# A change to a kernel

A Trainium2 kernel in raw Bass. Each change is traced through the code before it is run; then its result is given, and at the end why.

## The inputs

From the reference program:

~~~python
D_MODEL = 1024
BATCH = 1
SEQ = 512
DEPTH = 2
DEC_BATCH = 8
DEC_SEQ = 8
PAST_LEN = 4096
PAGE_SIZE = 128
N_EVEN = (DEPTH + 1) // 2
N_ODD = DEPTH // 2
HALF = D_MODEL // 2
MLSTM_HEADS = 4
MLSTM_HD = HALF // MLSTM_HEADS
RWKV_HD = 64
RWKV_HEADS = HALF // RWKV_HD
RWKV_W_LORA = 64
RWKV_A_LORA = 64
RWKV_G_LORA = 128
GLA_HEADS = 4
GLA_DK = HALF // 2 // GLA_HEADS
GLA_DV = HALF // GLA_HEADS
GLA_QK = GLA_HEADS * GLA_DK
GLA_GATE_RANK = 16
GLA_TAU = 16.0
S5_CH = HALF
S5_GROUP = 16
S5_GROUPS = S5_CH // S5_GROUP
S5_P = 64
D_FF = ((8 * D_MODEL // 3 + 255) // 256) * 256
CONV_W = 3
CHUNK = 64
EPS = 1e-6
RWKV_LN_EPS = 64e-5
M_INIT = -1e30
MLSTM_COLS = 4 * HALF + 2 * MLSTM_HEADS
RWKV_COLS = 3 * HALF + RWKV_W_LORA + RWKV_A_LORA + RWKV_G_LORA
EVEN_COLS = MLSTM_COLS + RWKV_COLS
GLA_COLS = 2 * GLA_QK + 2 * HALF + GLA_GATE_RANK
ODD_COLS = GLA_COLS + S5_CH
kernel_name = 'hybrid_mlstm_rwkv7_gla_s5_step'
~~~

The reference program's inputs, by name, type and shape:

~~~text
x_prompt: float32 [1, 512, 1024]
x_sample: float32 [8, 8, 1024]
state_mlstm_C: float32 [1, 8, 4, 128, 128]
state_mlstm_n: float32 [1, 8, 4, 128]
state_mlstm_m: float32 [1, 8, 4]
state_rwkv_S: float32 [1, 8, 8, 64, 64]
state_rwkv_shift: float32 [1, 8, 1792]
state_gla_S: float32 [1, 8, 4, 64, 128]
state_s5_re: float32 [1, 8, 32, 64]
state_s5_im: float32 [1, 8, 32, 64]
state_ffn_conv: float32 [2, 8, 2, 5632]
norm_mix: float32 [2, 1024]
norm_ffn: float32 [2, 1024]
norm_final: float32 [1024]
e_w_in: float32 [1, 1024, 3848]
e_b_if: float32 [1, 8]
e_mu: float32 [1, 1792]
e_w0: float32 [1, 512]
e_w_up: float32 [1, 64, 512]
e_a0: float32 [1, 512]
e_a_up: float32 [1, 64, 512]
e_g_up: float32 [1, 128, 512]
e_k_k: float32 [1, 512]
e_k_a: float32 [1, 512]
e_r_k: float32 [1, 512]
e_ln_m_g: float32 [1, 512]
e_ln_r_g: float32 [1, 512]
e_ln_r_b: float32 [1, 512]
e_w_out: float32 [1, 1024, 1024]
o_w_in: float32 [1, 1024, 2064]
o_a_up: float32 [1, 16, 256]
o_a_b: float32 [1, 256]
o_ln_g: float32 [1, 512]
o_lam_re: float32 [1, 32, 64]
o_lam_im: float32 [1, 32, 64]
o_log_step: float32 [1, 32]
o_b_re: float32 [1, 32, 64, 16]
o_b_im: float32 [1, 32, 64, 16]
o_c_re: float32 [1, 32, 16, 64]
o_c_im: float32 [1, 32, 16, 64]
o_d: float32 [1, 512]
o_w_glu: float32 [1, 512, 512]
o_w_out: float32 [1, 1024, 1024]
f_w_up: float32 [2, 1024, 5632]
f_conv_w: float32 [2, 3, 5632]
f_conv_b: float32 [2, 5632]
f_w_down: float32 [2, 2816, 1024]
~~~

## The kernel

This version passes the check below. Parts that the changes do not touch are left out, as marked.

~~~python
from contextlib import ExitStack
import numpy as np
import concourse.bass as bass
from concourse import mybir
from concourse.alu_op_type import AluOpType as ALU
F32 = mybir.dt.float32
ACT = mybir.ActivationFunctionType
AX = mybir.AxisListType
P = 128
D_MODEL, SEQ, DEC_BATCH, DEC_SEQ = 1024, 512, 8, 8
HALF = D_MODEL // 2
NSAMP = DEC_BATCH * DEC_SEQ
T = SEQ + NSAMP
TH = T // 2
KT = D_MODEL // P
D_FF = ((8 * D_MODEL // 3 + 255) // 256) * 256
FT = D_FF // P
# ... lines 18 to 21 left out
L = 128
LR = 64
NCH = SEQ // L
NCR = SEQ // LR
SG, SC, SP = 32, 16, 64
BL = 8
NB = T // BL
NBP = SEQ // BL
GRANK, GLA_TAU = 16, 16.0
# ... lines 31 to 37 left out
E_TILES = 30
O_TILES = 16
ADDS = ("e_out", "down0", "o_out", "down1")
# ... lines 41 to 46 stand in the diff
                  ("o_in", O_TILES), ("o_out", 8), ("ffn1", 2 * FT), ("down1", 8)):
    USE[_name] = _u
# ... lines 49 to 51 left out
for _name, _n in (("norm_mix", 16), ("norm_ffn", 16), ("norm_final", 8), ("mu", 14), ("w0", 4), ("a0", 4),
                  ("k_k", 4), ("k_a", 4), ("r_k", 4), ("ln_m_g", 4), ("ln_r_g", 4), ("ln_r_b", 4),
                  ("a_b", 2), ("o_ln_g", 4), ("o_d", 4), ("sgn", 1), ("b_if", 1)):
# ... lines 55 to 61 left out
for _name, _n in (("ident", 128), ("ones", 128), ("headones", 128), ("scan128", T), ("scan64", T),
                  ("mneg", 128), ("mneg_s", 64), ("gla", GLEV * 128), ("gla_s", 4 * 64),
                  ("rk", 5 * 64), ("rk_s", 5 * 64), ("seq", 8), ("idpair", 64), ("sel", 4 * 128)):
# ... lines 65 to 79 left out
    s, tt = i[:, None], i[None]
# ... lines 81 to 99 left out
class Chain:
    def __init__(self, eng, sem):
        self.eng, self.sem, self.n, self.i, self.per = eng, sem, 0, None, 0
    def __call__(self, ins):
        ins.then_inc(self.sem, 1)
        self.n += 1
        if self.i is None:
# ... lines 107 to 116 stand in the diff
    ctx = ExitStack()
# ... lines 118 to 123 stand in the diff
            def __init__(self):
                self.made = {}
            def __call__(self, name):
                if name not in self.made:
                    self.made[name] = sem(name)
# ... lines 129 to 137 stand in the diff
        ext = sb("ext", P, 2, 2 + SEQ + 10 * DEC_BATCH)
# ... lines 139 to 154 stand in the diff
            return v.rearrange(f"p ({' '.join(names)}) -> p {' '.join(names)}", **dict(zip(names[1:], shape[1:])))
# ... lines 156 to 161 left out
        ident, ones, headones = c_("ident", 128), c_("ones", 128), c_("headones", 128)
        sel = c_("sel", 512, 4).rearrange("p (h n) -> p h n", h=4)
        seqmask = c_("seq", 8)
        def tt(eng, out, a, b, op):
            return eng.tensor_tensor(out, a, b, op)
        def stt(out, a, s, b, op0, op1):
            return nc.vector.scalar_tensor_tensor(out=out, in0=a, scalar=s, in1=b, op0=op0, op1=op1)
        def bc(v, axis, n):
            v = v.unsqueeze(axis)
            shape = list(v.shape)
            shape[axis] = n
# ... lines 173 to 178 stand in the diff
        lora = at(W0, 2, 512)
        wif = at(W0 + 1024, KT, 36)
# ... lines 181 to 185 left out
        W2 = W1 + 8 * T
# ... lines 187 to 201 left out
        wlm = at(W4 + 128, 4, 8)
# ... lines 203 to 209 stand in the diff
        rkp = at(W1, 4, T)
# ... lines 211 to 214 left out
        PF = at(X0 + 1536, 2, 4, 64)
# ... lines 216 to 222 left out
        UVm = dring[:, 0:4096].rearrange("p (a q j n) -> p a q j n", a=2, q=4, j=8)
        actv = at(0, FT, T)
# ... lines 225 to 234 stand in the diff
        def all_free(eng, name, n):
            for s in range(2):
                eng.wait_ge(FREE[s], (USE[name] + n) // 2 + 1)
# ... lines 238 to 240 left out
        wad = at(10048, KT, GRANK)
# ... lines 242 to 263 left out
        ZZ = at(21504, 2, SG, NB)
# ... lines 265 to 268 left out
        gt = at(24064, SG, SC)
# ... lines 270 to 276 stand in the diff
        x0st = dring[:, 0:256].rearrange("p (g j) -> p g j", g=SG)
        x0sw = dring[:, 4352:4608].rearrange("p (g j) -> p g j", g=SG)
        SO = dring[:, 4608:4896].rearrange("p (g j) -> p g j", g=SG)
        st1 = dring[:, 4896:5152].rearrange("p (g j) -> p g j", g=SG)
        st2 = dring[:, 5152:5408].rearrange("p (g j) -> p g j", g=SG)
        tab = sqf[:, 0:768].rearrange("p (k g) -> p k g", g=SG)
        cur = sqf[:, 768:960].rearrange("p (a k g) -> p a k g", a=2, k=3)
# ... lines 284 to 292 left out
        def odd_sp(sp, stream, out):
# ... lines 294 to 297 left out
            sp.wait_ge(S("proj_done"), USE["o_in"] + O_TILES)
# ... lines 299 to 302 left out
            sp.dma_start(o["sG"], SSg).then_inc(S("sG_written"), 16)
            sp.wait_ge(S("ycat"), 12)
# ... lines 305 to 311 stand in the diff
                         up.rearrange("p a s b -> p a (s b)")).then_inc(S("u_scratched"), 16)
# ... lines 313 to 318 left out
            sp.wait_ge(S("s5_kc"), 8)
# ... lines 320 to 325 stand in the diff
            yv = y_scr.rearrange("(g c) t b -> t c g b", c=SC)
            for t in range(BL):
                sp.dma_start(yv[t], Yb[SC * t:SC * t + SC]).then_inc(S("y_scratched"), 16)
# ... lines 329 to 345 stand in the diff
            pool.wait_ge(S("s5_lam"), 1)
            neg = v_("sgn")
            chain(G.tensor_scalar(Gy[:, :, 0, :], BC4[:, 2], neg, -1.0, ALU.mult, ALU.mult))
            chain(G.tensor_scalar(gsw[:, 0], BC4[:, 3], neg, None, ALU.mult))
            for k in range(BL):
                g, sw, nsw = Gy[:, :, k, :], gsw[:, k % 2], gsw[:, (k + 1) % 2]
                r, i = bc(lr, 2, SC), bc(lis, 2, SC)
                chain(tt(G, Gy[:, :, k + 1, :], g, r, ALU.mult))
                chain(tt(G, gt, sw, i, ALU.mult))
                chain(tt(G, Gy[:, :, k + 1, :], Gy[:, :, k + 1, :], gt, ALU.subtract))
                chain(tt(G, nsw, sw, r, ALU.mult))
                chain(tt(G, gt, g, i, ALU.mult))
                tt(G, nsw, nsw, gt, ALU.add).then_inc(S("s5_g"), 1)
# ... lines 359 to 372 stand in the diff
                    last = mm(PP[2 + t][:, a, 0:TH], aup[:, t * P:(t + 1) * P], adown[:, a * TH:(a + 1) * TH])
# ... lines 374 to 377 left out
            for c in range(NCH + 1):
                n, c0 = (L, L * c) if c < NCH else (NSAMP, SEQ)
# ... lines 380 to 453 left out
            for b in range(8):
                if b >= 2:
                    pe.wait_ge(S("s5_zc"), b - 1)
                for e in range(4):
# ... lines 458 to 464 stand in the diff
                for e in range(4):
# ... lines 466 to 471 left out
            pe.wait_ge(S("glu_in"), 16)
            for m in range(4):
                for a in range(2):
                    for k in range(4):
# ... lines 476 to 485 stand in the diff
            evac("o_in", 2, 6, ACT.Copy, zo[:, 2:8, :])
            evac("o_in", 8, 4, ACT.Silu, zo[:, 8:12, :])
# ... lines 488 to 504 left out
            for c in range(NCH + 1):
                n, c0 = (L, L * c) if c < NCH else (NSAMP, SEQ)
# ... lines 507 to 516 left out
                act.sem_inc(S("hn_src"), 1)
# ... lines 518 to 524 stand in the diff
            A(t_c, t_c, ACT.Sin).then_inc(S("s5_trig"), 1)
            for b in range(8):
                act.wait_ge(S("s5_ft"), b + 1)
                A(FZT[:, 4 * b:4 * b + 4, :].rearrange("p a b -> p (a b)"), bank(b % 2), ACT.Copy).then_inc(
# ... lines 529 to 534 left out
            for b in range(8):
                act.wait_ge(S("s5_z"), b + 1)
                A(ZZ[:, 0, 4 * b:4 * b + 4, :].rearrange("p a b -> p (a b)"), bank(4 + b % 2)[:, 0:4 * NB],
                  ACT.Copy).then_inc(S("s5_zc"), 1)
            for b in range(8):
                act.wait_ge(S("s5_y"), b + 1)
                A(Yb[:, 4 * b:4 * b + 4, :].rearrange("p a b -> p (a b)"), bank(6 + b % 2)[:, 0:4 * NB],
                  ACT.Copy).then_inc(S("s5_yc"), 1)
# ... lines 543 to 545 left out
# ... lines 546 to 553 stand in the diff
                la, b_ = LA[:, t, :], BC[:, t, :]
                chain(stt(la, la, 0.0, b_, ALU.min, ALU.subtract))
# ... lines 556 to 626 left out
            for t in range(2):
# ... lines 628 to 630 left out
                tt(V, s4, s4, PP[t][:, :, :], ALU.add).then_inc(S("gs_st"), 1)
            head_norm("gn", zo[:, 0:4, :], LAX, GDV, mean=False)
            dve.wait_ge(S("sG_written"), 16)
            for h in range(4):
                stt(hT[:, h, :], zo[:, h, :], v_("o_ln_g", h), zo[:, 8 + h, :], ALU.mult,
                    ALU.mult).then_inc(S("ycat"), 1)
            dve.wait_ge(S("ycat"), 12)
# ... lines 638 to 644 stand in the diff
# ... lines 645 to 651 left out
                if shift:
# ... lines 653 to 659 stand in the diff
# ... lines 660 to 710 left out
            with dve.Fori(0, NBP // 2) as i:
                chain.loop(i, 8)
                for e in range(2):
                    z = ZZ[:, :, :, bass.ds(2 * i + e, 1)].rearrange("p k g a -> p k (g a)")
# ... lines 715 to 727 stand in the diff
# ... lines 728 to 731 left out
# ... lines 732 to 750 stand in the diff
                sp.dma_start(o[name], src).then_inc(S("out_written"), 16)
            sp.dma_start(cst[:], d["consts"]).then_inc(S("consts_in"), 16)
# ... lines 753 to 755 left out
            sp.dma_start(wif, d["w_if"]).then_inc(S("e_small_in"), 16)
# ... lines 757 to 773 left out
            sp.dma_start(o["sC"], Csf).then_inc(S("sC_written"), 16)
# ... lines 775 to 778 left out
            sp.wait_ge(S("rs_st"), 1)
# ... lines 780 to 786 stand in the diff
            if do_odd:
                odd_sp(sp, stream, out)
# ... lines 789 to 814 stand in the diff
                for k in range(KT):
                    pe.wait_ge(S("sq_ready"), 8 * n + k + 1)
# ... lines 817 to 844 stand in the diff
# ... lines 845 to 853 left out
            def mlstm():
# ... lines 855 to 870 left out
                for c in range(NCH + 1):
                    n, c0 = (L, L * c) if c < NCH else (NSAMP, SEQ)
# ... lines 873 to 928 left out
            def rwkv():
# ... lines 930 to 1088 left out
                for p in range(RP):
                    pe.wait_ge(S("rw_bonusc"), p + 1)
                    for a in range(2):
                        last = mm(PP[p][:, a, 0:TH], lora[:, 1, p * P:(p + 1) * P], zr[:, 13, a * TH:(a + 1) * TH])
# ... lines 1093 to 1118 stand in the diff
        def _(act):
            A = nc.scalar.activation
            chain = Chain(act, S("act_chain"))
            def norm(n):
                for k in range(KT):
                    if n == 0:
                        act.wait_ge(S("x_in"), 16 * KT)
                    else:
                        act.wait_ge(FREE[k % 2], USE[ADDS[n - 1]] // 2 + k // 2 + 2)
                    if 8 * n + k >= 2:
                        act.wait_ge(S("sq_used"), 8 * n + k - 1)
# ... lines 1130 to 1135 stand in the diff
                        act.wait_ge(S("proj_done"), 2 * i + (USE[name] + j0 + s + 1))
                        out = dst[:, bass.ds(2 * i + s, 1), :].rearrange("p a n -> p (a n)")
                        A(halves(out), pair(s), func, scale=scale).then_inc(FREE[s], 1)
            def to_ext(s, lead):
                e = ext[:, s, :]
                A(e[:, lead:lead + TH], PP[s][:, 0, 0:TH], ACT.Copy)
                A(e[:, lead + TH:lead + SEQ], PP[s][:, 1, 0:SEQ - TH], ACT.Copy)
                samp = e[:, lead + SEQ:lead + SEQ + (8 + lead) * 8].rearrange("p (j n) -> p j n", j=8)
                return A(samp[:, :, lead:lead + 8],
                         PP[s][:, 1, SEQ - TH:TH].rearrange("p (j n) -> p j n", j=8), ACT.Copy)
            def head_norm(nm, src, sqs, n, eps, mean=True):
                for h in range(4):
                    act.wait_ge(S("hn_xc" if mean else "hn_src"), HN[nm] + h + 1)
                    A(sqs[:, h, :], src[:, h, :], ACT.Square).then_inc(S("hn_sq"), 1)
                for h in range(4):
                    act.wait_ge(S("hn_var"), HN[nm] + h + 1)
# ... lines 1152 to 1165 stand in the diff
            chain(A(halves(r_f), PP[2][32:36, :, 0:TH], ACT.Identity, bias=v_("b_if", rows=4, r0=32)))
# ... lines 1167 to 1182 left out
            for c in range(NCH + 1):
                n, c0 = (L, L * c) if c < NCH else (NSAMP, SEQ)
# ... lines 1185 to 1231 left out
            for c in range(NCR + 1):
                if c >= 2:
                    act.wait_ge(S("rk_s"), c - 1)
                for q in range(2):
                    act.wait_ge(S("rk_tok"), 2 * c + q + 1)
                    A(tok[:, c % 2, 2 * q:2 * q + 2, :, :].rearrange("p a b c -> p (a b c)"), bank(4)[:, 0:384],
                      ACT.Copy).then_inc(S("rk_tokc"), 1)
# ... lines 1239 to 1242 left out
            r1_copy(NCR)
# ... lines 1244 to 1254 stand in the diff
        def _(dve):
            V = nc.vector
            chain = Chain(dve, S("dve_chain"))
            def norm(n, vname, k0, out=None):
                dve.wait_ge(S("rms_sqrt"), n + 1)
                chain(V.reciprocal(rstd[:, :], rstd[:, :]))
# ... lines 1261 to 1266 stand in the diff
                        dve.wait_ge(S("proj_done"), 2 * i + (USE[name] + s + 1))
                        x = xT[:, bass.ds(2 * i + s, 1), :].rearrange("p a n -> p (a n)")
                        tt(V, halves(x), pair(s), halves(x), ALU.add).then_inc(FREE[s], 1)
            def head_norm(nm, src, sqs, n, mean=True):
# ... lines 1271 to 1275 left out
                for h in range(4):
# ... lines 1277 to 1288 stand in the diff
                        samp = e[:, 2 + SEQ:2 + SEQ + 80].rearrange("p (j n) -> p j n", j=8)
                        par = convp[:, l, :].rearrange("p (t s k) -> p t s k", s=2, k=4)[
                            :, bass.ds(i, 1), s, :].rearrange("p a k -> p (a k)")
                        cin = convin.rearrange("p (t s) k -> p t s k", s=2)[:, bass.ds(i, 1), s, :].rearrange(
                            "p a k -> p (a k)").rearrange("p (j n) -> p j n", j=8)
                        cout = convout.rearrange("p (t s) k -> p t s k", s=2)[:, bass.ds(i, 1), s, :].rearrange(
                            "p a k -> p (a k)")
                        chain(V.tensor_copy(samp[:, :, 0:2], cin))
                        c = cv[:, s, :]
                        cs = c[:, SEQ:T].rearrange("p (j n) -> p j n", j=8)
                        V.tensor_scalar(c[:, 0:SEQ], e[:, 0:SEQ], par[:, 0:1], par[:, 3:4], ALU.mult, ALU.add)
                        chain(V.tensor_scalar(cs, samp[:, :, 0:8], par[:, 0:1], par[:, 3:4], ALU.mult, ALU.add))
                        for k in (1, 2):
                            stt(c[:, 0:SEQ], e[:, k:k + SEQ], par[:, k:k + 1], c[:, 0:SEQ], ALU.mult, ALU.add)
                            ins = stt(cs, samp[:, :, k:k + 8], par[:, k:k + 1], cs, ALU.mult, ALU.add)
                            if k == 1 or s == 0:
                                chain(ins)
                            else:
                                ins.then_inc(S("gate_conv"), 1)
                        V.tensor_copy(cout[:, 0:2], e[:, SEQ:SEQ + 2])
                        V.tensor_copy(cout[:, 2:18].rearrange("p (j n) -> p j n", j=8),
                                      samp[:, :, 8:10]).then_inc(S(f"ext_free{s}"), 1)
# ... lines 1311 to 1317 stand in the diff
                chain(V.tensor_tensor_scan(r_B, c_("scan128", T, 4), r_f, 0.0, ALU.mult, ALU.add))
                dve.wait_ge(S("e_small_in"), 80)
# ... lines 1320 to 1375 left out
            def mlstm():
# ... lines 1377 to 1386 left out
                for c in range(NCH + 1):
                    n, c0 = (L, L * c) if c < NCH else (NSAMP, SEQ)
# ... lines 1389 to 1475 left out
            def rwkv():
# ... lines 1477 to 1485 left out
                def level(c, k):
                    top = 5 if c < NCR else 2
                    for q in range(2):
# ... lines 1489 to 1494 left out
                        else:
                            dst = new[:, :, 1, :] if k < top else PF[:, c % 2, 2 * q:2 * q + 2, :]
# ... lines 1497 to 1537 left out
                for p in range(RP):
                    dve.wait_ge(S("rw_gate"), p + 1)
                    tt(V, halves(hT[:, 4 + p, :]), halves(yr[:, p, :]), pair(p), ALU.mult).then_inc(S("ycat"), 1)
            sq_tmp = sq
            for s in range(2):
                dve.sem_inc(FREE[s], 1)
            dve.wait_ge(S("vec_in"), 16)
# ... lines 1545 to 1562 stand in the diff
def _tiles(w):
# ... lines 1564 to 1569 left out
def host_arrays(x_prompt, x_sample, state_mlstm_C, state_mlstm_n, state_mlstm_m, state_rwkv_S, state_rwkv_shift,
# ... lines 1571 to 1585 left out
    wif = np.zeros((D_MODEL, 36), np.float32)
    wif[:, 0:4], wif[:, 32:36] = w[:, m4:m4 + 4], w[:, m4 + 4:m4 + 8]
    d["w_if"] = wif.reshape(KT, P, 36).transpose(1, 0, 2)
    d["w_down"] = np.concatenate([_tiles(a) for a in f_w_down])
# ... lines 1590 to 1661 left out
    return tuple(np.ascontiguousarray(a) for a in out)
~~~

## The check

Each version is built for the chip and then run in the instruction-level simulator with its race detector on. The run must end, and the outputs must be finite and agree with the reference within bounds. A version can fail by a data race, a semaphore race, a deadlock, NaN or inf, wrong values, a read of memory that it has not written, or a refusal by the build. The simulator fills memory that was never written with NaN and refuses most reads of bytes that still belong to an earlier tile.

## Change 1, to the kernel above

~~~diff
--- before.py
+++ after.py
@@ -41,6 +41,17 @@
 RUNS = {"e_in": (0, E_TILES), "e_out": (30, 8), "ffn0": (38, 2 * FT),
         "o_in": (38 + 2 * FT, O_TILES), "o_out": (54 + 2 * FT, 8), "ffn1": (62 + 2 * FT, 2 * FT)}
 W_TILES = 62 + 4 * FT
+DCH = ((0, 8), (8, 7), (15, 7))
+CHUNK0 = {}
+_u = 0
+for _name, _n in (("e_in", E_TILES), ("e_out", 8), ("ffn0", 2 * FT), ("down0", 24),
+                  ("o_in", O_TILES), ("o_out", 8), ("ffn1", 2 * FT), ("down1", 24)):
+    CHUNK0[_name] = _u
+    _u += _n
+SPLIT = {"e_in": 0, "e_out": 1, "ffn0": 2, "o_in": 3, "o_out": 4, "ffn1": 5}
+NEXT = {"e_in": "e_out", "e_out": "ffn0", "ffn0": "down0", "down0": "o_in", "o_in": "o_out", "o_out": "ffn1",
+        "ffn1": "down1", "down1": None}
+AHEAD = FT - KT
 USE = {}
 _u = 0
 for _name, _n in (("e_in", E_TILES), ("e_out", 8), ("ffn0", 2 * FT), ("down0", 8),
@@ -107,10 +118,12 @@
             self.eng.wait_ge(self.sem, self.n)
         else:
             self.eng.wait_ge(self.sem, self.i * self.per + self.n)
-    def loop(self, i, per):
+    def loop(self, i, per, first=0):
         self.i, self.per, self.start = i, per, self.n
+        self.n -= per * first
+        self.first = first
     def end_loop(self, times):
-        assert self.n - self.start == self.per, (self.n - self.start, self.per)
+        assert self.n + self.per * self.first - self.start == self.per, (self.n - self.start, self.per)
         self.n = self.start + self.per * times
         self.i = None
 def program(nc, d, o, stages):
@@ -118,6 +131,10 @@
     with ctx:
         def sb(name, *shape):
             return ctx.enter_context(nc.sbuf_tensor(name, list(shape), F32))
+        def both(name, *shape):
+            with nc.sbuf_tensor(name + "_r", list(shape), mybir.dt.float32r) as rounded:
+                pass
+            return sb(name, *shape), rounded
         def sem(name):
             return ctx.enter_context(nc.semaphore(name))
         class Sems:
@@ -129,9 +146,9 @@
                 return self.made[name]
         S = Sems()
         xT = sb("xT", P, KT, T)
-        hT = sb("hT", P, KT, T)
+        hT, hT_r = both("hT", P, KT, T)
         w_ring = sb("w_ring", P, 2, KT * P)
-        down_ring = sb("down_ring", P, 2, FT * P)
+        dual, dual_r = both("dual", P, 5632)
         cst = sb("cst", P, NCONST)
         vec = sb("vec", P, NVEC)
         convp = sb("convp", P, 2, CONVC)
@@ -139,16 +156,21 @@
         rstd = sb("rstd", P, T)
         sq = sb("sq", P, 2, T)
         NA = 28600
+        R0, R1_ = (0, 12672), (15896, 12672)
+        with nc.sbuf_tensor("arena_r0", [P, R0[1]], mybir.dt.float32r) as arena_r0:
+            with nc.sbuf_tensor("gap", [P, R1_[0] - R0[1]], F32):
+                with nc.sbuf_tensor("arena_r1", [P, R1_[1]], mybir.dt.float32r) as arena_r1:
+                    pass
         arena = sb("arena", P, NA)
         PP = [ctx.enter_context(nc.psum_tensor(f"PP{i}", [P, 2, 512], F32)) for i in range(4)]
         def bank(b, n=512):
             return PP[b // 2][:, b % 2, 0:n]
         def pair(i):
             return PP[i][:, :, 0:TH]
-        def at(off, *shape):
+        def at(off, *shape, mem=None):
             n = int(np.prod(shape))
             assert off + n <= NA, (off, n)
-            v = arena[:, off:off + n]
+            v = (arena if mem is None else mem)[:, off:off + n]
             if len(shape) == 1:
                 return v
             names = [f"a{i}" for i in range(len(shape))]
@@ -173,6 +195,10 @@
             return v.to_broadcast(shape)
         def mm(out, lhsT, rhs, start=True, stop=True):
             return nc.tensor.matmul(out, lhsT, rhs, start=start, stop=stop)
+        def mm3(out, w, w_low, x, x_low, start, stop):
+            mm(out, w, x, start, False)
+            mm(out, w, x_low, False, False)
+            return mm(out, w_low, x, False, stop)
         zm = at(0, 16, T)
         zr = at(9216, 14, T)
         W0 = 9216 + 14 * T
@@ -203,7 +229,26 @@
         r_mp, r_rl, r_dec, r_m0, r_mo = (rsm[0:4, k, :] for k in range(5))
         Cs = hT[:, :, :].rearrange("p a b -> p (a b)")[:, 0:4128].rearrange("p (h j n) -> p h j n", h=4, j=8)
         Csf = hT[:, :, :].rearrange("p a b -> p (a b)")[:, 0:4128].rearrange("p (g n) -> p g n", n=129)
-        dring = down_ring[:, :, :].rearrange("p a b -> p (a b)")
+        dring = dual[:, :]
+        class Rounded:
+            def __init__(self, f, r):
+                self.f, self.r = f, r
+        def on(where, off, *shape):
+            n = int(np.prod(shape))
+            if where == DUAL:
+                return Rounded(at(off, *shape, mem=dual), at(off, *shape, mem=dual_r))
+            r, base = (arena_r0, 0) if off < R1_[0] else (arena_r1, R1_[0])
+            assert off - base + n <= R1_[1]
+            return Rounded(at(off, *shape), at(off - base, *shape, mem=r))
+        DUAL, ARENA = 0, 1
+        w_hi, w_lo = (on(DUAL, o, 2, KT * P) for o in (0, 2 * KT * P))
+        wif_hi = on(DUAL, 5248, KT, 36)
+        wif_lo = on(ARENA, W2 + 6 * T, KT, 36)
+        wad_hi, wad_lo = (on(DUAL, 5248 + KT * GRANK * k, KT, GRANK) for k in range(2))
+        H_HI = {"e_in": [on(ARENA, W2 + T * k, T) for k in range(6)] + [on(DUAL, 4096 + T * k, T)
+                                                                      for k in range(2)]}
+        for name_, off in (("e_out", 4608), ("ffn0", 15896), ("o_in", 22848), ("o_out", 4608), ("ffn1", 15896)):
+            H_HI[name_] = [on(ARENA, off + T * k, T) for k in range(KT)]
         Km = dring[0:64, 0:4096].rearrange("p (h j n) -> p h j n", h=4, j=8)
         AR = at(0, 4, 2, T)
         BK = at(4608, 4, 2, T)
@@ -225,10 +270,11 @@
         cv = at(12672, 3, T)
         convin = at(14400, 2 * FT, 16)
         convout = at(15104, 2 * FT, 18)
+        act_lo = on(ARENA, 0, FT, T)
+        act_hi = on(ARENA, 15896, FT, T)
         block = ctx.enter_context(nc.Block())
         do_odd = stages > 1
         WL = [S("w_landed0"), S("w_landed1")]
-        DL = [S("down_landed0"), S("down_landed1")]
         FREE = [S("psum_free0"), S("psum_free1")]
         runs = ["e_in", "e_out", "ffn0"] + (["o_in", "o_out", "ffn1"] if do_odd else [])
         last_tile = RUNS[runs[-1]][0] + RUNS[runs[-1]][1]
@@ -270,7 +316,7 @@
         XX = at(26112, SG, NB + 1)
         BC4 = at(26112, 4, SG, SC)
         up = dring[:, 0:4 * T].rearrange("p (a s b) -> p a s b", a=4, s=BL)
-        wglu = dring[:, 2304:4352].rearrange("p (k n) -> p k n", k=4)
+        wglu = at(9216, 4, HALF)
         LAX = at(14784, 4, T)
         Yf_tok = at(0, 4, T)
         sgl = at(2304, 4, T)
@@ -305,7 +351,6 @@
             sp.wait_ge(S("out_written"), 16 * 6)
             sp.dma_start(tab[:, 0:3, :], d["s5_lam"]).then_inc(S("s5_in"), 16)
             sp.dma_start(BC4, d["s5_bc"]).then_inc(S("s5_in"), 16)
-            sp.dma_start(wglu, d["w_glu"]).then_inc(S("glu_in"), 16)
             sp.dma_start(x0sw, d["s5_x0"][:, 1]).then_inc(S("x0_in"), 16)
             sp.wait_ge(S("s5_up"), 1)
             sp.dma_start(u_scr.rearrange("(a p) s b -> p a (s b)", p=P),
@@ -320,6 +365,7 @@
             for s in range(BL):
                 sp.dma_start(Mt[SC * s:SC * s + SC, :, SC * s:P], Kb[:, :, 0:P - SC * s]).then_inc(S("M_in"), 16)
             sp.wait_ge(S("s5_zc"), 8)
+            sp.dma_start(wglu, d["w_glu"]).then_inc(S("glu_in"), 16)
             for r in range(2):
                 sp.dma_start(ZZ[64 * r:64 * r + 64, 1], ZZ[64 - 64 * r:128 - 64 * r, 0]).then_inc(S("zsw_in"), 16)
             sp.wait_ge(S("s5_yc"), 8)
@@ -329,17 +375,20 @@
             sp.wait_ge(S("y_scratched"), 16 * BL)
             sp.dma_start(Yf.rearrange("p a s b -> p a (s b)"),
                          y_scr.rearrange("(a p) s b -> p a (s b)", p=P)).then_inc(S("Y_in"), 16)
-            sp.wait_ge(S("s5_so"), 1)
+            sp.wait_ge(S("s5_scan"), 1)
             out("s5", SO)
             stream("o_out")
+            sp.wait_ge(S("proj_done"), USE["ffn1"])
+            sp.wait_ge(S("out_written"), 16 * 7)
+            sp.dma_start(convin, d["conv_state"][1]).then_inc(S("convin_in"), 16)
             stream("ffn1")
+            stream("down1")
             for s in range(2):
                 sp.wait_ge(S(f"ext_free{s}"), 1 + 7 + 2 * FT)
             out("conv1", convout)
             sp.wait_ge(S("h_ready"), 40)
             out("y", hT[:])
-        def odd_pool(pool):
-            chain = Chain(pool, S("pool_chain"))
+        def odd_pool(pool, chain):
             G = nc.gpsimd
             pool.wait_ge(S("ycat"), 12)
             G.memset(Mt.rearrange("p a b -> p (a b)"), 0.0).then_inc(S("s5_mzero"), 1)
@@ -359,14 +408,15 @@
                 pool.wait_ge(S("s5_g"), k + 1)
         def odd_pe(pe, norm, project, head_norm):
             norm(2)
-            pe.wait_ge(S("h_ready"), 24)
-            pe.wait_ge(S("o_small_in"), 32)
+            pe.wait_ge(S("h_lo"), 32)
+            pe.wait_ge(S("small_split"), 2)
             for a in range(2):
+                h = slice(a * TH, (a + 1) * TH)
                 for k in range(KT):
-                    last = mm(PP[2][0:GRANK, a, 0:TH], wad[:, k, :], hT[:, k, a * TH:(a + 1) * TH], k == 0,
-                              k == KT - 1)
+                    last = mm3(PP[2][0:GRANK, a, 0:TH], wad_hi.r[:, k, :], wad_lo.r[:, k, :],
+                               H_HI["o_in"][k].r[:, h], hT_r[:, k, h], k == 0, k == KT - 1)
             last.then_inc(S("ad_done"), 1)
-            project("o_in", hT)
+            project("o_in")
             pe.wait_ge(S("ad_copied"), 1)
             for t in range(2):
                 for a in range(2):
@@ -458,7 +508,7 @@
                     last = mm(bank(4 + b % 2)[:, e * NB:(e + 1) * NB], FZT[:, 4 * b + e, :], Ub[:, 4 * b + e, :])
                 last.then_inc(S("s5_z"), 1)
             pe.wait_ge(S("M_in"), 16 * BL)
-            pe.wait_ge(S("s5_scan"), 1)
+            pe.wait_ge(S("s5_scan"), 2)
             for b in range(8):
                 if b >= 2:
                     pe.wait_ge(S("s5_yc"), b - 1)
@@ -476,10 +526,10 @@
                         last = mm(PP[m][:, a, 0:TH], wglu[:, k, m * P:(m + 1) * P], Yf_tok[:, k, a * TH:(a + 1) * TH],
                                   k == 0, k == 3)
                 last.then_inc(S("s5_glu"), 1)
-            pe.wait_ge(S("ycat"), 16)
-            project("o_out", hT)
-        def odd_act(act, A, chain, norm, evac, head_norm):
+            project("o_out")
+        def odd_act(act, A, chain, norm, evac, head_norm, split_h):
             norm(2)
+            split_h("o_in")
             act.wait_ge(S("ad_done"), 1)
             A(halves(adown), PP[2][0:GRANK, :, 0:TH], ACT.Copy).then_inc(S("ad_copied"), 1)
             evac("o_in", 0, 2, ACT.Copy, zo[:, 0:2, :], GDK ** -0.5)
@@ -518,7 +568,7 @@
             head_norm("gn", zo[:, 0:4, :], LAX, GDV, EPS, mean=False)
             act.wait_ge(S("ycat"), 12)
             act.wait_ge(S("s5_in"), 32)
-            A(t_s, l_st, ACT.Exp).then_inc(S("s5_step"), 1)
+            A(t_s, l_st, ACT.Exp).then_inc(S("s5_trig"), 1)
             act.wait_ge(S("s5_ab"), 1)
             A(t_er, t_a, ACT.Exp)
             A(t_s, t_s, ACT.Sin)
@@ -546,8 +596,10 @@
             for m in range(4):
                 act.wait_ge(S("s5_glu"), m + 1)
                 A(halves(sgl[:, m, :]), pair(m), ACT.Sigmoid).then_inc(S("s5_sig"), 1)
-        def odd_dve(dve, V, chain, norm, residual, head_norm):
+            split_h("o_out")
+        def odd_dve(dve, V, chain, norm, residual, head_norm, split_h):
             norm(2, "norm_mix", 8)
+            split_h("o_in")
             dve.wait_ge(S("out_written"), 16 * 5)
             for t in range(2):
                 dve.wait_ge(S("gl_sp"), t + 1)
@@ -638,7 +690,7 @@
             for k in range(4):
                 last = V.tensor_copy(up[:, k], zo[:, 12 + k, :].rearrange("p (b s) -> p s b", s=BL))
             last.then_inc(S("s5_up"), 1)
-            dve.wait_ge(S("s5_step"), 1)
+            dve.wait_ge(S("s5_trig"), 1)
             chain(tt(V, t_a, l_re, t_s, ALU.mult))
             chain(tt(V, t_b, l_im, t_s, ALU.mult))
             for out, shift in ((t_s, 0.0), (t_c, np.pi / 2)):
@@ -653,7 +705,7 @@
                     ins.then_inc(S("s5_ab"), 1)
                 else:
                     chain(ins)
-            dve.wait_ge(S("s5_trig"), 1)
+            dve.wait_ge(S("s5_trig"), 2)
             chain(tt(V, lr, t_er, t_c, ALU.mult))
             chain(tt(V, li, t_er, t_s, ALU.mult))
             V.tensor_scalar(lis, li, v_("sgn"), None, ALU.mult).then_inc(S("s5_lam"), 1)
@@ -715,13 +767,13 @@
                     dst = XX[:, :, bass.ds(2 * i + e + 1, 1)].rearrange("p g a -> p (g a)")
                     step(cur[:, e], cur[:, 1 - e], z, dst)
                 chain.end_loop(NBP // 2)
-            V.tensor_copy(SO[:, :, 0], cur[:, 0, 0, :]).then_inc(S("s5_end"), 1)
+            V.tensor_copy(SO[:, :, 0], cur[:, 0, 0, :])
             dve.wait_ge(S("x0_in"), 32)
             x0 = x0st
             tt(V, st1, x0, bc(lr8, 2, 8), ALU.mult)
             chain(tt(V, st2, x0sw, bc(lis8, 2, 8), ALU.mult))
             chain(tt(V, st1, st1, st2, ALU.add))
-            tt(V, SO[:, :, 1:9], st1, ZZ[:, 0, :, NBP:NB], ALU.add).then_inc(S("s5_so"), 1)
+            tt(V, SO[:, :, 1:9], st1, ZZ[:, 0, :, NBP:NB], ALU.add).then_inc(S("s5_scan"), 1)
             V.tensor_copy(XX[:, :, NBP:NB], x0).then_inc(S("s5_scan"), 1)
             dve.wait_ge(S("Y_in"), 16)
             dve.wait_ge(S("s5_y"), 8)
@@ -732,19 +784,50 @@
             for m in range(4):
                 dve.wait_ge(S("s5_sig"), m + 1)
                 tt(V, hT[:, 4 + m, :], Yf_tok[:, m, :], sgl[:, m, :], ALU.mult).then_inc(S("ycat"), 1)
+            split_h("o_out")
             residual("o_out")
         @block.sync
         def _(sp):
             def stream(name):
-                t0, n = RUNS[name]
-                n = min(n, last_tile - t0 - 2)
-                if n <= 0:
+                c0 = CHUNK0[name]
+                if name in RUNS:
+                    t0, n = RUNS[name]
+                    with sp.Fori(0, (n - 2) // 2) as i:
+                        for s in range(2):
+                            sp.wait_ge(S("w_split"), 2 * i + (c0 + s + 1))
+                            sp.dma_start(w_ring[:, s, :], d["w"][bass.ds(2 * i + (t0 + 2 + s), 1)].rearrange(
+                                "a p n -> p (a n)")).then_inc(WL[s], 16)
+                    done = c0 + n
+                else:
+                    l = int(name[4:])
+                    def load(e, i):
+                        tile, j = e // 3, e % 3
+                        k0, nk = DCH[j]
+                        if i is None:
+                            sp.wait_ge(S("w_split"), c0 + e - 1)
+                            src = d["w_down"][8 * l + tile, :, k0 * P:(k0 + nk) * P]
+                        else:
+                            sp.wait_ge(S("w_split"), 6 * i + (c0 + e - 1))
+                            src = d["w_down"][bass.ds(2 * i + (8 * l + tile), 1), :, k0 * P:(k0 + nk) * P].rearrange(
+                                "a p n -> p (a n)")
+                        sp.dma_start(w_ring[:, e % 2, 0:nk * P], src).then_inc(WL[e % 2], 16)
+                    with sp.Fori(0, 3) as i:
+                        for e in range(2, 8):
+                            load(e, i)
+                    for e in range(20, 24):
+                        load(e, None)
+                    done = c0 + 24
+                nxt = NEXT[name]
+                if nxt is None:
                     return
-                with sp.Fori(0, n // 2) as i:
-                    for s in range(2):
-                        sp.wait_ge(S("proj_done"), 2 * i + (USE[name] + s + 1))
-                        sp.dma_start(w_ring[:, s, :], d["w"][bass.ds(2 * i + (t0 + 2 + s), 1)].rearrange(
-                            "a p n -> p (a n)")).then_inc(WL[s], 16)
+                for s in range(2):
+                    sp.wait_ge(S("w_split"), done + s - 1)
+                    if nxt in RUNS:
+                        sp.dma_start(w_ring[:, s, :], d["w"][RUNS[nxt][0] + s]).then_inc(WL[s], 16)
+                    else:
+                        k0, nk = DCH[s]
+                        sp.dma_start(w_ring[:, s, 0:nk * P], d["w_down"][8 * int(nxt[4:]), :, k0 * P:(k0 + nk) * P]
+                                     ).then_inc(WL[s], 16)
             nout = [0]
             def out(name, src):
                 nout[0] += 16
@@ -780,7 +863,10 @@
             sp.dma_start(o["sS"], SS).then_inc(S("sS_written"), 16)
             stream("e_out")
             sp.wait_ge(S("sS_written"), 16)
+            sp.wait_ge(S("proj_done"), USE["ffn0"])
+            sp.dma_start(convin, d["conv_state"][0]).then_inc(S("convin_in"), 16)
             stream("ffn0")
+            stream("down0")
             for s in range(2):
                 sp.wait_ge(S(f"ext_free{s}"), 1 + 7 + FT)
             out("conv0", convout)
@@ -789,26 +875,59 @@
             if not do_odd:
                 all_free(sp, "down0", 8)
                 out("y", xT[:])
-            sp.wait_ge(S("sC_written"), 16)
+            for n in ("sC_written", "sS_written", "sG_written"):
+                sp.wait_ge(S(n), 16)
             sp.wait_ge(S("out_written"), nout[0])
         @block.gpsimd
         def _(pool):
+            G = nc.gpsimd
+            chain = Chain(pool, S("pool_chain"))
+            def split(w, hi, lo, sem):
+                chain(tt(G, hi.r, w, w, ALU.max))
+                tt(G, lo.r, w, hi.f, ALU.subtract).then_inc(sem, 1)
+            def chunk(s, n=KT * P):
+                hi, lo = (Rounded(v.f[:, s, 0:n], v.r[:, s, 0:n]) for v in (w_hi, w_lo))
+                split(w_ring[:, s, 0:n], hi, lo, S("w_split"))
+            def project(name, first=0):
+                with pool.Fori(first, RUNS[name][1] // 2) as i:
+                    chain.loop(i, 2, first)
+                    for s in range(2):
+                        pool.wait_ge(WL[s], 16 * i + 16 * (CHUNK0[name] // 2 + 1))
+                        pool.wait_ge(S("proj_done"), 2 * i + (USE[name] + s - 1))
+                        chunk(s)
+                    chain.end_loop(RUNS[name][1] // 2 - first)
             def down(l):
-                pool.wait_ge(S("proj_done"), USE["e_out" if l == 0 else "o_out"] + 8)
-                if l == 1:
-                    pool.wait_ge(S("out_written"), 16 * 7)
-                pool.dma_start(convin, d["conv_state"][l]).then_inc(S("convin_in"), 16)
-                for s in range(2):
-                    pool.dma_start(down_ring[:, s, :], d["w_down"][8 * l + s]).then_inc(DL[s], 16)
-                with pool.Fori(0, 3) as i:
-                    for s in range(2):
-                        pool.wait_ge(S("proj_done"), 2 * i + (USE[f"down{l}"] + s + 1))
-                        pool.dma_start(down_ring[:, s, :], d["w_down"][bass.ds(2 * i + (8 * l + 2 + s), 1)].rearrange(
-                            "a p n -> p (a n)")).then_inc(DL[s], 16)
+                pool.wait_ge(S("proj_done"), USE[f"down{l}"] - 1)
+                with pool.Fori(0, 4) as i:
+                    chain.loop(i, 6)
+                    for e in range(6):
+                        tile, j = e // 3, e % 3
+                        pool.wait_ge(WL[e % 2], 48 * i + 16 * (CHUNK0[f"down{l}"] // 2 + e // 2 + 1))
+                        if j == 1:
+                            pool.wait_ge(S("proj_done"), 2 * i + (USE[f"down{l}"] + tile))
+                        else:
+                            pool.wait_ge(S("chunk_used"), 4 * i + (16 * l + 2 * tile + (j == 2)))
+                        chunk(e % 2, DCH[j][1] * P)
+                    chain.end_loop(4)
+            pool.wait_ge(S("e_small_in"), 16 * 5)
+            split(wif, wif_hi, wif_lo, S("small_split"))
+            for s in range(2):
+                pool.wait_ge(WL[s], 16)
+                chunk(s)
+            project("e_in", 1)
+            pool.wait_ge(S("rs_st"), 1)
+            project("e_out")
+            project("ffn0")
             down(0)
-            if do_odd:
-                odd_pool(pool)
-                down(1)
+            pool.wait_ge(S("chunk_used"), 16)
+            pool.wait_ge(S("o_small_in"), 32)
+            split(wad, wad_hi, wad_lo, S("small_split"))
+            project("o_in")
+            odd_pool(pool, chain)
+            pool.wait_ge(S("s5_scan"), 2)
+            project("o_out")
+            project("ffn1")
+            down(1)
         @block.tensor
         def _(pe):
             def norm(n):
@@ -817,28 +936,38 @@
                     for a in range(2):
                         last = mm(PP[3][:, a, 0:TH], ones, sq[:, k % 2, a * TH:(a + 1) * TH], k == 0, k == KT - 1)
                     last.then_inc(S("sq_used"), 1)
-            def project(name, rhs):
+            def project(name):
                 t0, n = RUNS[name]
+                pe.wait_ge(S("h_lo"), 8 * (SPLIT[name] + 1))
                 with pe.Fori(0, n // 2) as i:
                     for s in range(2):
-                        pe.wait_ge(WL[s], 16 * i + 16 * (t0 // 2 + 1))
+                        pe.wait_ge(S("w_split"), 2 * i + (CHUNK0[name] + s + 1))
                         pe.wait_ge(FREE[s], i + (USE[name] // 2 + 1))
                         for a in range(2):
+                            h = slice(a * TH, (a + 1) * TH)
                             for k in range(KT):
-                                last = mm(PP[s][:, a, 0:TH], w_ring[:, s, k * P:(k + 1) * P],
-                                          rhs[:, k, a * TH:(a + 1) * TH], k == 0, k == KT - 1)
+                                c = slice(k * P, (k + 1) * P)
+                                last = mm3(PP[s][:, a, 0:TH], w_hi.r[:, s, c], w_lo.r[:, s, c],
+                                           H_HI[name][k].r[:, h], hT_r[:, k, h], k == 0, k == KT - 1)
                         last.then_inc(S("proj_done"), 1)
             def down(l):
-                pe.wait_ge(S("act_ready"), FT * (l + 1))
+                c0 = CHUNK0[f"down{l}"]
                 with pe.Fori(0, 4) as i:
                     for s in range(2):
-                        pe.wait_ge(DL[s], 16 * i + 16 * (4 * l + 1))
                         pe.wait_ge(FREE[s], i + (USE[f"down{l}"] // 2 + 1))
-                        for a in range(2):
-                            for k in range(FT):
-                                last = mm(PP[s][:, a, 0:TH], down_ring[:, s, k * P:(k + 1) * P],
-                                          actv[:, k, a * TH:(a + 1) * TH], k == 0, k == FT - 1)
-                        last.then_inc(S("proj_done"), 1)
+                        for j, (k0, nk) in enumerate(DCH):
+                            c = (3 * s + j) % 2
+                            pe.wait_ge(S("w_split"), 6 * i + (c0 + 3 * s + j + 1))
+                            pe.wait_ge(S("act_lo"), FT * l + (AHEAD if k0 + nk <= AHEAD else FT if k0 + nk == FT
+                                                              else k0 + nk))
+                            for a in range(2):
+                                h = slice(a * TH, (a + 1) * TH)
+                                for k in range(k0, k0 + nk):
+                                    b = slice((k - k0) * P, (k - k0 + 1) * P)
+                                    last = mm3(PP[s][:, a, 0:TH], w_hi.r[:, c, b], w_lo.r[:, c, b],
+                                               act_hi.r[:, (k + KT) % FT, h], act_lo.r[:, k, h], k == 0,
+                                               k == FT - 1)
+                            last.then_inc(S("proj_done" if j == 2 else "chunk_used"), 1)
             def head_norm(nm, src, sqs, avg, mean=True):
                 if mean:
                     for h in range(4):
@@ -1093,26 +1222,25 @@
                     last.then_inc(S("rw_gate"), 1)
             pe.wait_ge(S("consts_in"), 16)
             norm(0)
-            pe.wait_ge(S("h_ready"), 8)
-            pe.wait_ge(S("e_small_in"), 16 * 5)
+            pe.wait_ge(S("h_lo"), 8)
+            pe.wait_ge(S("small_split"), 1)
             for a in range(2):
+                h = slice(a * TH, (a + 1) * TH)
                 for k in range(KT):
-                    last = mm(PP[2][0:36, a, 0:TH], wif[:, k, :], hT[:, k, a * TH:(a + 1) * TH], k == 0, k == KT - 1)
+                    last = mm3(PP[2][0:36, a, 0:TH], wif_hi.r[:, k, :], wif_lo.r[:, k, :],
+                               H_HI["e_in"][k].r[:, h], hT_r[:, k, h], k == 0, k == KT - 1)
             last.then_inc(S("gates_done"), 1)
-            project("e_in", hT)
+            project("e_in")
             mlstm()
             rwkv()
-            pe.wait_ge(S("ycat"), 8)
-            project("e_out", hT)
+            project("e_out")
             norm(1)
-            pe.wait_ge(S("h_ready"), 16)
-            project("ffn0", hT)
+            project("ffn0")
             down(0)
             if do_odd:
                 odd_pe(pe, norm, project, head_norm)
                 norm(3)
-                pe.wait_ge(S("h_ready"), 32)
-                project("ffn1", hT)
+                project("ffn1")
                 down(1)
                 norm(4)
         @block.scalar
@@ -1130,6 +1258,14 @@
                     A(sq[:, k % 2, :], xT[:, k, :], ACT.Square).then_inc(S("sq_ready"), 1)
                 act.wait_ge(S("sq_used"), 8 * n + 8)
                 A(halves(rstd[:, :]), pair(3), ACT.Sqrt, scale=1.0 / D_MODEL, bias=EPS).then_inc(S("rms_sqrt"), 1)
+            def split_h(name):
+                q = SPLIT[name]
+                for k in range(KT):
+                    if name[1:] == "_out":
+                        act.wait_ge(S("ycat"), (0 if name == "e_out" else 8) + k + 1)
+                    else:
+                        act.wait_ge(S("h_ready"), 8 * {"e_in": 0, "ffn0": 1, "o_in": 2, "ffn1": 3}[name] + k + 1)
+                    A(H_HI[name][k].r, hT[:, k, :], ACT.Copy).then_inc(S("h_hi"), 1)
             def evac(name, j0, n, func, dst, scale=1.0):
                 with act.Fori(0, n // 2) as i:
                     for s in range(2):
@@ -1152,14 +1288,25 @@
                     A(halves(sqs[:, h, :]), pair(h), ACT.Sqrt, scale=1.0 / n, bias=eps).then_inc(S("hn_std"), 1)
             def ffn(l):
                 base = USE[f"ffn{l}"]
-                with act.Fori(0, FT) as i:
-                    for s in range(2):
-                        act.wait_ge(S("proj_done"), 2 * i + (base + s + 1))
-                        act.wait_ge(S(f"ext_free{s}"), i + (1 + 7 + FT * l))
-                        to_ext(s, 2).then_inc(FREE[s], 1)
-                    act.wait_ge(S("gate_conv"), i + (1 + FT * l))
-                    A(cv[:, 2, :], cv[:, 1, :], ACT.Silu).then_inc(S("silu_done"), 1)
+                for first, end in ((0, AHEAD), (AHEAD, FT)):
+                    with act.Fori(first, end) as i:
+                        for s in range(2):
+                            act.wait_ge(S("proj_done"), 2 * i + (base + s + 1))
+                            act.wait_ge(S(f"ext_free{s}"), i + (1 + 7 + FT * l))
+                            to_ext(s, 2).then_inc(FREE[s], 1)
+                        act.wait_ge(S("gate_conv"), i + (1 + FT * l))
+                        A(cv[:, 2, :], cv[:, 1, :], ACT.Silu).then_inc(S("silu_done"), 1)
+                        if end == AHEAD:
+                            act.wait_ge(S("act_ready"), i + (1 + FT * l))
+                            src, dst = (v[:, bass.ds(i + o, 1), :].rearrange("p a n -> p (a n)")
+                                        for v, o in ((actv, 0), (act_hi.r, KT)))
+                            A(dst, src, ACT.Copy).then_inc(S("act_hi"), 1)
+                act.wait_ge(S("proj_done"), base + 2 * FT)
+                for k in range(AHEAD, FT):
+                    act.wait_ge(S("act_ready"), k + 1 + FT * l)
+                    A(act_hi.r[:, k - AHEAD, :], actv[:, k, :], ACT.Copy).then_inc(S("act_hi"), 1)
             norm(0)
+            split_h("e_in")
             act.wait_ge(S("vec_in"), 16)
             act.wait_ge(S("gates_done"), 1)
             A(halves(r_i), PP[2][0:4, :, 0:TH], ACT.Identity, bias=v_("b_if", rows=4))
@@ -1244,11 +1391,15 @@
             u_copy(NCR)
             y_copy(NCR)
             head_norm("rn", yr, AR[:, :, 0, :], RHD, RWKV_EPS)
+            split_h("e_out")
             norm(1)
+            act.wait_ge(S("out_written"), 16 * 4)
+            split_h("ffn0")
             ffn(0)
             if do_odd:
-                odd_act(act, A, chain, norm, evac, head_norm)
+                odd_act(act, A, chain, norm, evac, head_norm, split_h)
                 norm(3)
+                split_h("ffn1")
                 ffn(1)
                 norm(4)
         @block.vector
@@ -1261,6 +1412,10 @@
                 for k in range(KT):
                     stt(hT[:, k, :], xT[:, k, :], v_(vname, k0 + k), rstd[:, :], ALU.mult,
                         ALU.mult).then_inc(S("h_ready"), 1)
+            def split_h(name):
+                for k in range(KT):
+                    dve.wait_ge(S("h_hi"), 8 * SPLIT[name] + k + 1)
+                    tt(V, hT_r[:, k, :], hT[:, k, :], H_HI[name][k].f, ALU.subtract).then_inc(S("h_lo"), 1)
             def residual(name):
                 with dve.Fori(0, 4) as i:
                     for s in range(2):
@@ -1277,12 +1432,9 @@
                     dve.wait_ge(S("hn_std"), HN[nm] + h + 1)
                     chain(V.reciprocal(sqs[:, h, :], sqs[:, h, :]))
                     chain(tt(V, src[:, h, :], src[:, h, :], sqs[:, h, :], ALU.mult))
-            def ffn(l):
+            def conv_pair(l, i):
                 base = USE[f"ffn{l}"] // 2
-                dve.wait_ge(S("convin_in"), 16 * (l + 1))
-                chain(V.memset(ext[:, :, 0:2], 0.0))
-                with dve.Fori(0, FT) as i:
-                    chain.loop(i, 7)
+                if True:
                     for s in range(2):
                         dve.wait_ge(FREE[s], i + (base + 2))
                         e = ext[:, s, :]
@@ -1311,7 +1463,23 @@
                     dve.wait_ge(S("silu_done"), i + (1 + FT * l))
                     out = actv[:, bass.ds(i, 1), :].rearrange("p a n -> p (a n)")
                     tt(V, out, cv[:, 0, :], cv[:, 2, :], ALU.mult).then_inc(S("act_ready"), 1)
-                    chain.end_loop(FT)
+            def ffn(l):
+                chain(V.memset(ext[:, :, 0:2], 0.0))
+                dve.wait_ge(S("convin_in"), 16 * (l + 1))
+                for first, end in ((0, AHEAD), (AHEAD, FT)):
+                    with dve.Fori(first, end) as i:
+                        chain.loop(i, 7, first)
+                        conv_pair(l, i)
+                        if end == AHEAD:
+                            dve.wait_ge(S("act_hi"), i + (1 + FT * l))
+                            lo, x, hi = (v[:, bass.ds(i + o, 1), :].rearrange("p a n -> p (a n)")
+                                         for v, o in ((act_lo.r, 0), (actv, 0), (act_hi.f, KT)))
+                            tt(V, lo, x, hi, ALU.subtract).then_inc(S("act_lo"), 1)
+                        chain.end_loop(end - first)
+                for k in range(AHEAD, FT):
+                    dve.wait_ge(S("act_hi"), k + 1 + FT * l)
+                    tt(V, act_lo.r[:, k, :], actv[:, k, :], act_hi.f[:, k - AHEAD, :],
+                       ALU.subtract).then_inc(S("act_lo"), 1)
             def mlstm_rows():
                 dve.wait_ge(S("ml_softplus"), 1)
                 chain(stt(r_f, r_f, 0.0, r_B, ALU.min, ALU.subtract))
@@ -1545,18 +1713,22 @@
             dve.wait_ge(S("consts_in"), 16)
             dve.wait_ge(S("x_in"), 16 * KT)
             norm(0, "norm_mix", 0)
+            split_h("e_in")
             mlstm_rows()
             token_shift()
             mlstm()
             rwkv_prep()
             rwkv()
+            split_h("e_out")
             residual("e_out")
             norm(1, "norm_ffn", 0)
+            split_h("ffn0")
             ffn(0)
             residual("down0")
             if do_odd:
-                odd_dve(dve, V, chain, norm, residual, head_norm)
+                odd_dve(dve, V, chain, norm, residual, head_norm, split_h)
                 norm(3, "norm_ffn", 8)
+                split_h("ffn1")
                 ffn(1)
                 residual("down1")
                 norm(4, "norm_final", 0)
~~~

### Trace

1. The diff in order.
   - Tables `DCH`, `CHUNK0`, `SPLIT`, `NEXT`, `AHEAD`.
   - `Chain.loop`/`end_loop` gain `first`.
   - `both`, `arena_r0`, `arena_r1`: float32r names over `hT`, `dual` and the arena. `dual` replaces `down_ring`.
   - `mm3`; maps `w_hi`, `w_lo`, `wif_*`, `wad_*`, `H_HI`, `act_lo`, `act_hi`.
   - `wglu` moves to arena 9216 and loads after `s5_zc`.
   - `s5_step` folds into `s5_trig`; `s5_so` folds into `s5_scan`.
   - SP `stream` now waits `w_split`, carries down chunks and preloads the next run; `convin` moves to SP.
   - Pool splits weights.
   - PE projects with three matmuls, in chunks for down.
   - ACT and DVE gain `split_h` and split activations in `ffn`.

2. Addresses. `both` opens a float32r tensor, closes it, then opens the F32 one, so both take the same start. `dual` is 5632 floats, and `down_ring` was 2*22*128 = 5632, so there is no growth. `arena_r0` spans 0..12672, the gap is 3224, and `arena_r1` spans 15896..28568, under 28600. `w_hi` is 0..2048 and `w_lo` 2048..4096. Two `H_HI["e_in"]` tiles are 4096..5248. `wif_hi` ends at 5536 and the second `wad` half at 5504. No overlap arises among tiles live together. `W2` is only partly printed, so the room behind `W2+6*T` is left undecided.

3. Chain arithmetic. With FT=22 and AHEAD=14, DVE's first loop starts at N with 7 per trip, and `end_loop(14)` gives N+98. The second has first=14, so n returns to N; trip i=14 waits N+98+1, which is right. The assertion gives N+7+98-(N+98)=7. `conv_pair` chains 4 for s=0 and 3 for s=1, which is 7. Pool `project("e_in", 1)`: n is 3 after `wif` and two chunks, minus 2; at i=1 the first wait is 1+1+2=4, right.

4. Can a ring slot be overwritten too soon? Run tile t0+2+s+2i waits `2 * i + (c0 + s + 1)`, meaning chunk 2i+s has been split. `w_split` sits on the second Pool op, which is the last reader. Down chunk e waits c0+e-1, so chunk e-2 is split. Trip i=2, e=7 is chunk 19; `range(20, 24)` finishes. The preload waits done-1 and done. Each `WL[s]` has one DMA in flight at a time, as the Trainium skill's DMA engine page demands of a shared count.

5. Can Pool overwrite `w_hi` while PE reads it? Runs: the tile at 2i+s waits proj_done USE+2i+s-1, so tile two back is finished. Down, e=0: chunk_used 4i+16l covers the preceding tile's j=1, which used slot 0. e=1: proj_done USE+2i covers the previous j=2. e=2: chunk_used +1 covers e=0. e=3: +2 covers e=1. e=4: proj_done +1 covers e=2. e=5: +3 covers e=3. For l=0, e=0, `USE["down0"] - 1` covers ffn tile 42. Entering `o_in`, slot 0 was last used by chunk 22, whose end is chunk_used 16; `pool.wait_ge(S("chunk_used"), 16)` stands there. Entering `ffn1`, `o_out` is a run, so proj_done suffices.

6. PE counts. CHUNK0 is 0, 30, 38, 82, 106, 122, 130, 174, all even, and `(3 * s + j) % 2` and Pool's `e % 2` agree. WL on down: trip 1 adds 48, three loads per slot. Accumulation: `k == 0` starts once per bank and the down chunks continue it; `PP[s][:, a]` are separate banks, so no clear strikes an open group. The float32r operands were each written under a float32r name: Pool for weights, ACT for high parts, DVE for low parts.

7. Activation order. ACT's `split_h` waits h_ready 1..8, 9..16, 17..24, 25..32, matching norms 0 to 3, or ycat 1..8 and 9..16. DVE waits h_hi 8*SPLIT+k+1 before overwriting `hT` through `hT_r`, so the copy has been read. PE waits h_lo 8, 16, 24, 32, 40, 48. `norm(4)` writes full values again before `out("y", hT[:])`.

8. FFN overlap. `H_HI["ffn0"]` is 15896..20504 and is read until the last ffn tile. Early `act_hi` slots are i+8, from 20504 to 28568. Slots 0..7 are written after `act.wait_ge(S("proj_done"), base + 2 * FT)`. `act_lo` lies on `actv`, and DVE waits `act_hi` before replacing it. PE's chunk waits are 14, 15, 22 plus 22l; they cover k up to 7, 14 and 21.

9. Does moving `convin` to SP form a cycle? SP waits proj_done USE["ffn0"], which needs only e_out chunks already streamed, then streams ffn0. DVE needs `convin_in` 16, which this supplies. PE may run four ffn tiles before DVE. At l=1, proj_done USE["ffn1"] needs o_out tiles from the stream before it. No cycle.

10. Dual reuse in the odd layer. Pool's `o_out` chunks write 0..4096, where `up` and `x0st` lay. `pool.wait_ge(S("s5_scan"), 2)` follows the DVE copy of `x0`, the last printed reader. `SO` at 4608 is untouched. `st2` covers part of `wad_hi`, but PE read that before o_in. In the even layer Km and UVm are covered by `rs_st`; the lines that raise it are left out.

11. Merged semaphores. `s5_trig` is raised by ACT alone, Exp then Sin, and waited 1 then 2. `s5_scan` is raised by DVE alone, `SO` first, then `XX`. SP's wait for 1 therefore follows `SO`; PE waits for 2. The PSUM page calls the VectorE and ScalarE queues strict FIFO, so neither wait is met by the wrong increment.

12. `wglu` at 9216..11264 loads after `s5_zc` 8, so PE's FZT reads are over; what occupies those columns then is in left-out lines. `H_HI["o_out"]` at 4608..9216 is written after all four sigmoids. `H_HI["ffn0"]` waits out_written 64, though the printed lines do not place `SS`, whose DMA has its own semaphore.

13. Weighing. The printed handshakes all count out and no operand is illegal by the pages. The riskiest new access is Pool rewriting `w_hi` slot 0 on entering o_in, closed by chunk_used 16. Residual doubt lies in unseen overlays (`SS`, the tenant under `wglu`, `W2`). The forecast is that the version passes.

Verdict before the run: it passes the check (chance of passing: 72 in 100).

### Result

The version was refused by the build.

~~~text
AssertionError: tensor_tensor on nc.gpsimd: max with in0 dt.float32, in1 dt.float32 and out dt.float32r has no Pool-engine datapath: with a floating-point out the Pool engine runs only pow, or add, subtract and mult on floating-point inputs (neuron-cc: NCC_IBIR766 "the Pool engine only supports pow/add/subtract/mult for float TensorTensor", or NCC_IXCG966 / NCC_IXCG083 when in0 is a 32- or 64-bit integer); use nc.vector.tensor_tensor
  line 881, in program: @block.gpsimd
  line 913, in _: split(wif, wif_hi, wif_lo, S("small_split"))
  line 886, in split: chain(tt(G, hi.r, w, w, ALU.max))
  line 188, in tt: return eng.tensor_tensor(out, a, b, op)
~~~

## Trying a fix

The build stops at the first Pool split, `split(wif, wif_hi, wif_lo, S("small_split"))`. Its first instruction is `chain(tt(G, hi.r, w, w, ALU.max))`: a tensor_tensor on `nc.gpsimd` with float32 inputs and a float32r output. The message lists the only operations for a floating-point output there as pow, add, subtract and mult, so max is refused. Change 1 added this line; max of `w` with itself serves only to write `w` rounded into the float32r name. The same helper serves `wad` and every weight chunk, while its second line uses subtract, which the list admits. A repair that keeps the Pool's chain and its counts has to write the unchanged value through `hi.r` by a permitted operation, on Pool, as one chained instruction. Multiplying by the immediate 1.0 does so; moving it to `nc.vector` would break the Pool's chain and its counts.

~~~diff
--- before.py
+++ after.py
@@ -884,5 +884,5 @@
             chain = Chain(pool, S("pool_chain"))
             def split(w, hi, lo, sem):
-                chain(tt(G, hi.r, w, w, ALU.max))
+                chain(G.tensor_scalar(hi.r, w, 1.0, None, ALU.mult))
                 tt(G, lo.r, w, hi.f, ALU.subtract).then_inc(sem, 1)
             def chunk(s, n=KT * P):
~~~

The product with 1.0 equals the weight, and only the float32r output rounds it, as the max was meant to do. It remains one Pool instruction with one chain increment, so the loop counts of 2 and 6 hold; `odd_pool` already uses `G.tensor_scalar` with mult. The risk is that Pool's float32r output is refused or not rounded in this form, or that a later race or overlay was hidden behind the build stop. A pass is more likely than not. Chance of passing: 68 in 100.

The patched version read memory that it had not written, or went out of bounds.

~~~text
RuntimeError: Attempt to read data for sbuf tensor dual (id: 11) accessed memory that's potentially conflicting with
  - dual_r (line 135, 
~~~

### A second try, on top of the first

The refusal over `ALU.max` is gone, and a fault behind it now shows. The message, cut after "line 135", reports a read named `dual` of bytes that conflict with `dual_r`, the tensor that `both` opens and closes before it opens `dual` at the same address. The first such read in Pool's order is in `split`: `hi.r` is written through `dual_r`, then the subtraction reads `hi.f`, which is `dual`. The bytes belong to the name that wrote them. Change 1 reads every high part this way: DVE's `split_h` reads `H_HI[name][k].f`, and `ffn` reads `act_hi.f` twice, across `arena` and its float32r names. A repair has to read each high part under the name that wrote it, so all four reads take `.r`. Order and counts stay as they are.

~~~diff
--- before.py
+++ after.py
@@ -885,5 +885,5 @@
             def split(w, hi, lo, sem):
                 chain(G.tensor_scalar(hi.r, w, 1.0, None, ALU.mult))
-                tt(G, lo.r, w, hi.f, ALU.subtract).then_inc(sem, 1)
+                tt(G, lo.r, w, hi.r, ALU.subtract).then_inc(sem, 1)
             def chunk(s, n=KT * P):
                 hi, lo = (Rounded(v.f[:, s, 0:n], v.r[:, s, 0:n]) for v in (w_hi, w_lo))
@@ -1416,5 +1416,5 @@
                 for k in range(KT):
                     dve.wait_ge(S("h_hi"), 8 * SPLIT[name] + k + 1)
-                    tt(V, hT_r[:, k, :], hT[:, k, :], H_HI[name][k].f, ALU.subtract).then_inc(S("h_lo"), 1)
+                    tt(V, hT_r[:, k, :], hT[:, k, :], H_HI[name][k].r, ALU.subtract).then_inc(S("h_lo"), 1)
             def residual(name):
                 with dve.Fori(0, 4) as i:
@@ -1474,10 +1474,10 @@
                             dve.wait_ge(S("act_hi"), i + (1 + FT * l))
                             lo, x, hi = (v[:, bass.ds(i + o, 1), :].rearrange("p a n -> p (a n)")
-                                         for v, o in ((act_lo.r, 0), (actv, 0), (act_hi.f, KT)))
+                                         for v, o in ((act_lo.r, 0), (actv, 0), (act_hi.r, KT)))
                             tt(V, lo, x, hi, ALU.subtract).then_inc(S("act_lo"), 1)
                         chain.end_loop(end - first)
                 for k in range(AHEAD, FT):
                     dve.wait_ge(S("act_hi"), k + 1 + FT * l)
-                    tt(V, act_lo.r[:, k, :], actv[:, k, :], act_hi.f[:, k - AHEAD, :],
+                    tt(V, act_lo.r[:, k, :], actv[:, k, :], act_hi.r[:, k - AHEAD, :],
                        ALU.subtract).then_inc(S("act_lo"), 1)
             def mlstm_rows():
~~~

After the patch each high part is written and read under one float32r name, and PE already reads it so. The addresses and values are the same, so no wait or count moves. New risk: Pool or DVE may refuse a float32 input beside a float32r one. The cut message also leaves room for another reader of `dual`, and a left-out line may read arena bytes last written under a float32r name. Passing is somewhat more likely than not. Chance of passing: 57 in 100.

The patched version passed the check.

The run confirms that mult by 1.0 on Pool builds and that the four `.r` reads pass together; it was not run on a chip. The multiply removes the operation that the build refused, and nothing of the change is given up. The last patch only renames four reads: they take the same bytes at the same addresses in the same order, so it quiets the simulator's check on which tile owns the bytes and mends no ordering or overlay. The reads through `arena` were not tested alone. The second try places all the DVE reads across `arena`, but two `e_in` tiles that `split_h` reads lie in `dual`.

## Why change 1 failed

Two rules decide the case. The first comes from the build's message: on Pool, a `tensor_tensor` with a floating-point output may only be pow, or add, subtract or mult on floating-point inputs. Before change 1 Pool split no weights, and the printed `tensor_tensor` calls of `odd_pool` use only mult, subtract and add.

The second comes from the check, which refuses most reads of bytes that still belong to an earlier tile. A float32r tensor opened and closed before its F32 twin is such an earlier tile, though both have one address. Apart from the few reads that the check lets pass, what is written through it has to be read through it. Before the change `hT`, `down_ring` and `arena` had one name each, so no printed access crossed from one name to another. The runs bear out both rules: a read of `dual` was refused once max was gone, and the version passed when the high parts were read under their float32r names.

On a chip. The build refuses this version, so no program exists and nothing reaches a chip.

The trace in hindsight. Step 6 left a gap: its legality check stopped at who writes each float32r name: "Pool for weights". Step 13 built on it with "no operand is illegal by the pages" and wrongly forecast a pass. It never asked whether Pool can execute max there. Step 4 named the second Pool instruction as the last reader and passed over the first without quoting its `ALU.max`. That printed line shows the operation, and `G = nc.gpsimd` the engine; the dtypes follow from the `.r` view and the F32 tensors that `sb` makes. Max was new among the printed Pool calls and called for a check.

Steps 2 and 6 also looked at the two names only for their addresses and their writers. The low parts are computed from `hi.f`, `H_HI[name][k].f` and `act_hi.f`, views through which the printed lines write no high part. No step examined those reads. The second run refused a read of `dual`, and the patched version reads all of them under `.r`.

Step 10 also misstates an overlap: `st2`, at 5152 to 5408, covers all of `wad_hi` (5248 to 5376) and the first 32 columns of `wad_lo`, not just part of `wad_hi`. PE has read both before o_in, so its conclusion stands.

To carry over. When a change moves new arithmetic onto the Pool engine, check each `tensor_tensor` operation against its dtypes: per the message, a floating-point output allows only pow, or add, subtract and mult on floating-point inputs. Where a buffer has two names, check also that each read uses the name that wrote the bytes.
